# A change to a kernel

A Trainium2 kernel in Tile. Each change is traced through the code before it is run; then its result is given, and at the end why.

## The inputs

From the reference program:

~~~python
D_MODEL = 1024
BATCH = 1
SEQ = 512
DEPTH = 2
N_HEADS = 16
HEAD_DIM = D_MODEL // N_HEADS
D_FF = -(-8 * D_MODEL // (3 * 256)) * 256
N_A_LAYERS = DEPTH // 2
N_B_LAYERS = DEPTH - N_A_LAYERS
BLOCK = 128
ROPE_THETA = 10000.0
NORM_EPS = 1e-6
DILATED_BRANCHES = ((128, 1), (512, 4), (2048, 16))
kernel_name = "yoco_stickbreak_dilated_hybrid"
_drawn_inputs = setup_inputs
def setup_inputs(seed: int = 0) -> dict:
    key = jax.random.key(seed)
    ks = jax.random.split(key, 14)
    d, f = D_MODEL, D_FF
    nrm = lambda k, shape, fan: jax.random.normal(k, shape, jnp.float32) * fan ** -0.5
    gain = lambda k, shape: 1.0 + 0.02 * jax.random.normal(k, shape, jnp.float32)
    return {
        "x": jax.random.normal(ks[0], (BATCH, SEQ, d), jnp.float32),
        "norm_mix": gain(ks[1], (DEPTH, d)),
        "w_qkv_a": nrm(ks[2], (N_A_LAYERS, d, 3 * d), d),
        "w_o_a": nrm(ks[3], (N_A_LAYERS, d, d), d),
        "norm_kv": gain(ks[4], (d,)),
        "w_kv": nrm(ks[5], (d, 2 * d), d),
        "w_q_b": nrm(ks[6], (N_B_LAYERS, d, d), d),
        "w_o_b": nrm(ks[7], (N_B_LAYERS, d, d), d),
        "norm_ffn": gain(ks[8], (DEPTH, d)),
        "w_gate": nrm(ks[9], (DEPTH, d, f), d),
        "w_up": nrm(ks[10], (DEPTH, d, f), d),
        "w_down": nrm(ks[11], (DEPTH, f, d), f),
        "norm_final": gain(ks[12], (d,)),
    }
def setup_inputs(seed=0):
    import zlib
    import numpy as np
    out = dict(_drawn_inputs(seed))
    spreads = {}
    factors = {'norm_mix': 3.496, 'norm_kv': 8.0, 'norm_ffn': 3.107, 'norm_final': 2.889}
    for name, (base, spread) in spreads.items():
        noise = np.random.default_rng([zlib.crc32(name.encode()), seed]).standard_normal(out[name].shape)
        drawn = base * np.exp(spread * noise) if base else spread * noise
        out[name] = __import__('jax').numpy.asarray(drawn.astype(out[name].dtype))
    for name, factor in factors.items():
        out[name] = (out[name] * factor).astype(out[name].dtype)
    return out
~~~

## The kernel

This version passes the check below. Lines that stand in the diff are not repeated here, as marked.

~~~python
import numpy as np
from contextlib import ExitStack, contextmanager
import concourse.bass as bass
import concourse.tile as tile
from concourse import mybir
F = mybir.dt.float32
FR = mybir.dt.float32r
BF = mybir.dt.bfloat16
AF = mybir.ActivationFunctionType
OP = mybir.AluOpType
PSUM = bass.MemoryType.PSUM
D = 1024
S = 512
NH = 16
HD = 64
FF = 2816
NP = NH // 2
NF = FF // 128
EPS = 1e-6
PARTS = [(0, 6), (6, 12), (12, 18), (18, 22)]
NEG = -1.0e30
FILL = (3, 3)
O_ORDER = [(g, q) for g in range(3) for q in range(3)] + [(0, 3), (1, 3), (2, 3)] + [(3, q) for q in range(4)]
G_MIX0, G_MIX1, G_KV, G_FFN0, G_FFN1, G_FIN = (8 * i for i in range(6))
def ffn_order():
    seq = []
    done = 0
    for i, (a, b) in enumerate(PARTS):
        upto = min(b + 2, NF) if i + 1 < len(PARTS) else NF
        for f in range(done, upto):
            seq.append(("gu", f))
        done = upto
        seq.append(("dn", i))
    return seq
def mixer_order():
    return ([("qk", 0), ("v", 0), ("qk", 1), ("v", 1), ("qk", 2), ("qk", 3), ("v", 2), ("qk", 4), ("qk", 5),
             ("v", 3), ("qk", 6), ("qk", 7)] + [("o", g) for g in range(4)])
def raw_list():
    raws = []
    for layer in range(2):
        raws += [(kind, layer, i) for kind, i in mixer_order()]
        for kind, i in ffn_order():
            if kind == "gu":
                raws.append(("gu", layer, i))
            else:
                raws += [("dn", layer, i, n) for n in range(0, 8, 2)]
    return raws
def raw_width(r):
    if r[0] == "dn":
        a, b = PARTS[r[2]]
        return 2 * 128 * (b - a)
    return 2048
def pack_weights(w_qkv_a, w_o_a, w_kv, w_q_b, w_o_b, w_gate, w_up, w_down):
    def cols(m, n):
        k = m.shape[0] // 128
        return m[:, 128 * n:128 * n + 128].reshape(k, 128, 128).transpose(1, 0, 2).reshape(128, -1)
    def block(m, r):
        return m[:, 256 * r[2]:256 * r[2] + 256].reshape(8, 128, 256).transpose(1, 0, 2).reshape(128, -1)
    wq = [w_qkv_a[0][:, :D], w_q_b[0]]
    wk = [w_qkv_a[0][:, D:2 * D], w_kv[:, :D]]
    wv = [w_qkv_a[0][:, 2 * D:], w_kv[:, D:]]
    wo = [w_o_a[0], w_o_b[0]]
    parts = []
# ... lines 64 to 72 stand in the diff
            b = [block(wo[l], (0, 0, g)) for g in range(4)]
            t = [b[g][:, 512 * q:512 * q + 512] for g, q in O_ORDER[4 * r[2]:4 * r[2] + 4]]
        elif r[0] == "gu":
            t = [cols(w_gate[l], r[2]), cols(w_up[l], r[2])]
        else:
            a, b = PARTS[r[2]]
            m = w_down[l][128 * a:128 * b]
            t = [cols(m, r[3]), cols(m, r[3] + 1)]
            if crossed(r):
                h = t[0].shape[1] // 2
                t = [t[0][:, :h], t[1][:, :h], t[0][:, h:], t[1][:, h:]]
        parts.append(np.concatenate(t, axis=1).reshape(-1))
    return np.concatenate(parts)
def crossed(r):
# ... lines 87 to 104 stand in the diff
    sin = np.sin(ang).astype(np.float32).T
    cs = np.concatenate([np.tile(cos, (4, 1)), np.tile(np.concatenate([-sin, sin]), (2, 1))], axis=1)
    return np.ascontiguousarray(cst), np.ascontiguousarray(cs)
class Weights:
    RB = 2
    AHEAD = 3
    def __init__(self, tc, pool, wflat, gains):
        self.tc, self.nc, self.pool, self.w, self.gains = tc, tc.nc, pool, wflat, gains
        self.raws = raw_list()
        self.units = []
        for i, r in enumerate(self.raws):
            n = raw_width(r)
            for j in range(4):
                gain = None
                if r[1] == 1 and r[0] == "qk":
                    gain = ("k", (G_MIX1, G_KV)[j // 2] + 4 * (j % 2))
                elif r[1] == 1 and r[0] == "v":
                    gain = ("v", G_KV + 2 * j)
                self.units.append((i, j * n // 4, n // 4, gain))
        self.offs = np.concatenate([[0], np.cumsum([128 * raw_width(r) for r in self.raws])]).tolist()
        self.rt = {}
        self.wt = {}
        self.nraw = self.nprep = self.nsplit = self.nget = 0
    def load(self, pieces=1):
        i = self.nraw
        if i >= len(self.raws):
            return
        n = raw_width(self.raws[i])
        t = self.pool.tile([128, 2048], F, name="raw", bufs=self.RB)
        m = n // pieces
        def dma(j):
            self.nc.sync.dma_start(t[:, m * j:m * j + m], bass.AP(
                tensor=self.w.tensor, offset=self.w.offset + self.offs[i] + m * j, ap=[[n, 128], [1, m]]))
        self.rt[i] = t
        self.nraw += 1
        if pieces > 1:
            return [lambda j=j: dma(j) for j in range(pieces)]
        dma(0)
    def prep(self):
        u = self.nprep
        if u >= len(self.units):
            return
        i, o, n, gain = self.units[u]
        if i not in self.rt:
            return
        if gain and gain[0] == "k":
            v = self.rt[i][:, o:o + n].rearrange("p (k c) -> p k c", c=128)
            g = self.gains[:, gain[1]:gain[1] + 4]
            self.nc.gpsimd.tensor_mul(v, v, g[:, :, None].to_broadcast([128, 4, 128]))
        self.nprep += 1
    def split(self):
        u = self.nsplit
        nc = self.nc
        i, o, n, gain = self.units[u]
        while self.nraw <= i:
            self.load()
        while self.nprep <= u:
            self.prep()
        v = self.rt[i][:, o:o + n]
        hi = self.pool.tile([128, 512], FR, name="whi", bufs=self.AHEAD + 1)
        lo = self.pool.tile([128, 512], FR, name="wlo", bufs=self.AHEAD + 1)
        if gain and gain[0] == "v":
            for k in range(2):
                g = self.gains[:, gain[1] + k:gain[1] + k + 1]
                c = slice(256 * k, 256 * k + 256)
                nc.scalar.activation(hi[:, c], v[:, c], AF.Copy, scale=g)
                nc.vector.scalar_tensor_tensor(lo[:, c], v[:, c], g, hi[:, c].bitcast(F),
                                               op0=OP.mult, op1=OP.subtract)
        else:
            nc.scalar.activation(hi[:, :n], v, AF.Copy)
            nc.vector.tensor_sub(lo[:, :n], v, hi[:, :n].bitcast(F))
        self.wt[u] = (hi, lo)
        self.nsplit += 1
        if u % 4 == 3:
            self.load()
        self.prep()
        self.prep()
    def get(self, kind):
        u = self.nget
        while self.nsplit <= min(u + self.AHEAD, len(self.units) - 1):
            self.split()
        assert self.raws[self.units[u][0]][0] == kind, (self.raws[self.units[u][0]], kind)
        self.nget += 1
        return self.wt.pop(u)
def trunk(ctx, tc, xT, gains_d, wflat, cst_d, cs_d, outT):
    nc = tc.nc
# ... lines 191 to 197 stand in the diff
    X = sb.tile([128, 8, 2, 512], FR, name="X")
    VO = sb.tile([128, 9, 1024], FR, name="VO")
    R = sb.tile([128, 512], F, name="R")
    ACC = sb.tile([128, 512], F, name="ACC")
# ... lines 202 to 211 stand in the diff
    idf = cst[:, 128:256]
    maskB = cst[:, 256:768]
    W = Weights(tc, sb, wflat, gains)
    def TS():
        return sb.tile([128, 512], F, name="s", bufs=3)
    def T(name, dt=F, k=1):
        shape = [128, 512] if k == 1 else [128, k, 512]
        return rings["pool"].tile(shape, dt, name=name, bufs=rings["n"][name])
    @contextmanager
    def phase(name, n):
        with tc.tile_pool(name=name, bufs=1, reuse_waits="tile") as p:
            rings.update(pool=p, n=n)
            yield
    nz = [0]
    def zb():
        return ps.tile([128, 512], F, name="z", bufs=3)
    def tb():
        return ps.tile([128, 512], F, name="t", bufs=2)
    def zbank():
        nz[0] += 1
        return zb() if (nz[0] - 1) % 5 < 3 else tb()
    def pjbank():
        return ps.tile([128, 512], F, name="pj", bufs=2)
    def avbank():
        return ps.tile([128, 512], F, name="av", bufs=1)
    def mm(out, a, b, start, stop):
        pe.matmul(out, a, b, start=start, stop=stop, skip_group_check=True)
    def mm3(out, wh, wl, xh, xl, start, stop):
        mm(out, wh, xh, start, False)
        mm(out, wh, xl, False, False)
# ... lines 242 to 248 stand in the diff
        sp.dma_start(H[:, c, :], xT[:, c, :])
        if c % 2 == 0:
            first[c // 2]()
# ... lines 252 to 262 stand in the diff
            act.activation(X[:, c, 0, :], h, AF.Copy)
            dve.tensor_sub(X[:, c, 1, :], h, X[:, c, 0, :].bitcast(F))
        else:
            g = gains[:, gain + c:gain + c + 1]
            act.activation(X[:, c, 0, :], h, AF.Copy, scale=g)
            dve.scalar_tensor_tensor(X[:, c, 1, :], h, g, X[:, c, 0, :].bitcast(F),
                                     op0=OP.mult, op1=OP.subtract)
        square_chunk(c, eng)
    SQ = []
    def square_chunk(c, eng, alone=False):
        h = H[:, c, :]
        if alone:
            SQ.append(TS())
            act.activation(SQ[0], h, AF.Square)
        elif c == 0:
            act.activation(ACC, h, AF.Square)
        else:
# ... lines 280 to 286 stand in the diff
            for c in range(4):
                mm(p[:, c:c + 1], t[:, 128 * c:128 * c + 128], ones[:, 0:1], i == 0 and c == 0,
# ... lines 289 to 300 stand in the diff
        q = zbank()
        for c in range(4):
            pe.transpose(q[:, 128 * c:128 * c + 128], rtok[:, c:c + 1].to_broadcast([128, 128]), idf)
        act.activation(R, q, AF.Copy)
    def proj_pieces(done):
        st = {}
        def piece(j):
            if j == 0:
                st["p"] = pjbank()
            if j % 2 == 0:
                st["w"] = W.get("qk")
            wh, wl = st["w"]
            for k in (2 * j, 2 * j + 1):
                c = slice(128 * (k % 4), 128 * (k % 4) + 128)
                mm3(st["p"], wh[:, c], wl[:, c], X[:, k, 0, :], X[:, k, 1, :], k == 0, k == 7)
        return [lambda j=j: piece(j) for j in range(4)], lambda: done(st["p"])
    def split_base(t, scale):
        hl = T("hl", FR, 2)
        if scale == 1.0:
            act.activation(hl[:, 0, :], t, AF.Copy)
            dve.tensor_sub(hl[:, 1, :], t, hl[:, 0, :].bitcast(F))
        else:
            act.activation(hl[:, 0, :], t, AF.Copy, scale=scale)
            dve.scalar_tensor_tensor(hl[:, 1, :], t, scale, hl[:, 0, :].bitcast(F),
                                     op0=OP.mult, op1=OP.subtract)
        return hl
    MOV, STA = {}, {}
    def to_moving(p, hl):
        for i in range(2):
            t = T("mov", FR, 2)
            for j in range(2):
                sp.dma_start(t[64 * j:64 * j + 64].bitcast(F), hl[64 * i:64 * i + 64].bitcast(F))
            MOV[2 * p + i] = t
    def to_stationary(p, hl):
        for i in range(2):
            t = T("sta", FR)
            for j in range(2):
                sp.dma_start(t[64 * j:64 * j + 64, :].bitcast(F), hl[64 * i:64 * i + 64, j, :].bitcast(F))
            STA[2 * p + i] = t
    def scaled(p):
        t = T("tq")
        dve.tensor_mul(t, p, R)
        return t
    def rope(p):
        t0, sw, t1 = T("rp"), T("rp"), T("rp")
        act.activation(t0, p, AF.Copy)
        for g in range(4):
            sp.dma_start(sw[32 * g:32 * g + 32, :], t0[32 * (g ^ 1):32 * (g ^ 1) + 32, :])
        dve.tensor_mul(t1, p, CS[:, 0, :])
# ... lines 350 to 363 stand in the diff
            if j == 0:
                st["b"] = [bank(), bank()]
            if j % 2 == 0:
                st["w"] = W.get("v")
            wh, wl = st["w"]
            w = slice(256 * (j % 2), 256 * (j % 2) + 256)
            for c in range(4):
                x = slice(128 * c, 128 * c + 128)
                out = st["b"][c // 2][:, 256 * (c % 2):256 * (c % 2) + 256]
                mm(out, X[:, j, 0, x], wh[:, w], j == 0 and c % 2 == 0, False)
                mm(out, X[:, j, 0, x], wl[:, w], False, False)
                mm(out, X[:, j, 1, x], wh[:, w], False, j == 7)
        def done():
            for b in range(2):
                t = TS()
                for c in range(2):
                    n = slice(256 * c, 256 * c + 256)
                    act.activation(t[:, n], st["b"][b][:, n], AF.Copy, scale=rtok[:, 2 * b + c:2 * b + c + 1])
                for i in range(2):
                    v = VO[:, vslot(2 * g + i), 512 * b:512 * b + 512].rearrange("p (c e d) -> p c e d", c=2, e=4)
                    src = t.rearrange("p (c i h d) -> p c i h d", c=2, i=2, h=2)[:, :, i]
# ... lines 385 to 395 stand in the diff
        t = T("tf")
        act.activation(t[m], bank[c], AF.Copy)
        dve.tensor_add(ACC[m], bank[m], t[m])
        if i == 1:
# ... lines 400 to 579 stand in the diff
        vslot = lambda p: (slot0 + p) % 9
        oslot = lambda p: (slot0 + 8 + p) % 9
        with phase(f"at{layer}", B_RINGS if layer else A_RINGS):
            def whole(fs_done):
                for f in fs_done[0]:
# ... lines 585 to 591 stand in the diff
            for f in ends:
                f()
            whole(v_pieces(0, vslot, zbank))()
            whole(sta_pieces(layer, 1))()
            n_mov, n_sta = rings["n"]["mov"], rings["n"]["sta"]
            fill = []
            def later(pieces_done, after):
                pieces, done = pieces_done
                fill.extend((-1, f) for f in pieces[:-1])
                fill.append((after, lambda a=pieces[-1], b=done: (a(), b())))
            for kind, i in mixer_order()[2:]:
                if kind == "qk":
                    if i > 1:
                        later(sta_pieces(layer, i), 2 * i + 1 - n_sta)
                    later(mov_pieces(layer, i), 2 * i + 1 - n_mov)
                elif kind == "v":
                    later(v_pieces(i, vslot, pjbank), -1)
            ob = {}
            def o_piece(g, kp, n, bank=None):
                if n == 0:
                    ob[g, "w"] = W.get("o")
                    if kp == 0:
                        ob[g] = [bank(), bank()]
                wh, wl = ob[g, "w"]
                for kk in range(2):
                    k = 2 * kp + kk
                    c = slice(256 * kk + 128 * n, 256 * kk + 128 * n + 128)
                    o = VO[:, oslot(k), :]
                    mm3(ob[g][n], wh[:, c], wl[:, c], o[:, 0:512], o[:, 512:1024], k == 0, k == 7)
                if kp == 3:
                    residual(2 * g + n, ob[g][n])
                    norm_chunk(2 * g + n, gain_next, dve)
            for kp in range(3):
                for n in range(2):
                    fill.append((4 * kp + 5, lambda kp=kp, n=n: o_piece(0, kp, n, pjbank)))
            def filler(z):
                for _ in range(FILL[layer]):
                    if fill and fill[0][0] <= z:
                        fill.pop(0)[1]()
            def then():
                while fill:
                    fill.pop(0)[1]()
# ... lines 634 to 640 stand in the diff
    def ffn(layer, slot0, done):
        gs = {}
        cnt = [slot0]
        def gu(f):
            banks = []
            for j in range(2):
                p = zbank()
                for k in range(8):
                    if k % 4 == 0:
                        wh, wl = W.get("gu")
                    c = slice(128 * (k % 4), 128 * (k % 4) + 128)
# ... lines 652 to 658 stand in the diff
            act.activation(t, t, AF.Silu)
            if f == NF - 1:
                act.activation(nrm[:, 12:13], t[:, 0:1], AF.Sqrt, bias=1.0, scale=0.0)
            pool.tensor_mul(t, t, R)
            dve.tensor_mul(t, t, pu)
            slot = cnt[0] % 9
            cnt[0] += 1
            g = VO[:, slot, :]
            act.activation(g[:, 0:512], t, AF.Copy)
            dve.tensor_sub(g[:, 512:1024], t, g[:, 0:512].bitcast(F))
            gs[f] = g
        def down(i):
            a, b = PARTS[i]
            m = b - a
            last = i == len(PARTS) - 1
            st = {}
            def half(n, j):
                wh, wl = W.get("dn")
                if j == 0:
                    st[n] = pjbank()
                for k in range(j * m // 2, j * m // 2 + m // 2):
                    c = slice(128 * (k - j * m // 2), 128 * (k - j * m // 2) + 128)
                    g = gs[a + k]
                    mm3(st[n], wh[:, c], wl[:, c], g[:, 0:512], g[:, 512:1024], k == 0, k == m - 1)
            order = [(n, j) for n in range(8) for j in range(2)]
            if last:
                order[:4] = [(0, 0), (1, 0), (0, 1), (1, 1)]
            for n, j in order:
                half(n, j)
                if j == 1:
                    residual(n, st[n])
                    if last:
                        done(n)
        for kind, i in ffn_order():
            (gu if kind == "gu" else down)(i)
    for c in range(8):
        norm_chunk(c, G_MIX0, dve)
    sp.dma_start(CS, cs_d.rearrange("p (a n) -> p a n", a=2))
    mixer(0, 0, G_FFN0)
    ffn(0, 0, lambda n: norm_chunk(n, None, dve))
    mixer(1, 4, G_FFN1)
    def last(n):
# ... lines 701 to 707 stand in the diff
def kernel(x, norm_mix, w_qkv_a, w_o_a, norm_kv, w_kv, w_q_b, w_o_b,
           norm_ffn, w_gate, w_up, w_down, norm_final):
    import concourse.bacc as _bacc
    from concourse.bass_utils import run_bass_kernel_spmd as _run
    a = [np.asarray(v) for v in (x, norm_mix, w_qkv_a, w_o_a, norm_kv, w_kv, w_q_b, w_o_b,
                                 norm_ffn, w_gate, w_up, w_down, norm_final)]
    (x, norm_mix, w_qkv_a, w_o_a, norm_kv, w_kv, w_q_b, w_o_b,
     norm_ffn, w_gate, w_up, w_down, norm_final) = a
    cst, cs = shape_constants()
    col = lambda g: g.reshape(8, 128).T
    arrays = {
        "xT": np.ascontiguousarray(x.reshape(S, 8, 128).transpose(2, 1, 0)),
        "gains": np.ascontiguousarray(np.concatenate(
            [col(norm_mix[0]), col(norm_mix[1]), col(norm_kv), col(norm_ffn[0]), col(norm_ffn[1]),
             col(norm_final)], axis=1)),
        "wflat": pack_weights(w_qkv_a, w_o_a, w_kv, w_q_b, w_o_b, w_gate, w_up, w_down),
        "cst": cst,
        "cs": cs,
    }
    nc = _bacc.Bacc("TRN2", target_bir_lowering=False, num_devices=1)
    ins = [nc.dram_tensor(k, v.shape, F, kind="ExternalInput").ap() for k, v in arrays.items()]
    out = nc.dram_tensor("outT", (128, 8, S), F, kind="ExternalOutput").ap()
    with tile.TileContext(nc) as tc, ExitStack() as ctx:
        trunk(ctx, tc, *ins, out)
    r = _run(nc, [arrays], core_ids=[0])
    o = np.asarray(r.results[0]["outT"])
    return np.ascontiguousarray(o.transpose(2, 1, 0).reshape(1, S, D))
~~~

## The check

Each version is built for the chip and then run in the instruction-level simulator with its race detector on. The run must end, and the outputs must be finite and agree with the reference within bounds. A version can fail by a data race, a semaphore race, a deadlock, NaN or inf, wrong values, a read of memory that it has not written, or a refusal by the build. The simulator fills memory that was never written with NaN and refuses most reads of bytes that still belong to an earlier tile. Tile gives a tile its slot at its first write; tiles of one tag take their slots in the order in which the code first writes them, while other ready work may be reordered; a deadlock over slots is found when the kernel is built.

## Change 1, to the kernel above

~~~diff
--- before.py
+++ after.py
@@ -64,9 +64,7 @@
     for r in raw_list():
         l = r[1]
         if r[0] == "qk":
-            t = [cols(wk[l], r[2]), cols(wq[l], r[2])]
-            if l == 1:
-                t = t[::-1]
+            t = [cols(wq[l], r[2]), cols(wk[l], r[2])]
         elif r[0] == "v":
             t = [block(wv[l], r)]
         elif r[0] == "o":
@@ -87,18 +85,16 @@
     return r[0] == "dn" and r[2] == len(PARTS) - 1 and r[3] == 0
 def shape_constants():
     i = np.arange(128)
-    tri = np.where(i[:, None] >= i[None, :], -1.0, 0.0)
     ones = np.ones((128, 128))
     ident = np.eye(128)
-    diag = np.where(i[:, None] >= i[None, :], NEG, 0.0)
-    negd = np.concatenate([np.full((128, 128), NEG), diag], axis=1)
+    diag = np.where(i[None, :] >= i[:, None], NEG, 0.0)
     blocks = []
     for off in (256, 256, 128, 0):
         d = off + i[:, None] - i[None, :]
         c = (d <= 128).astype(np.float64) + (d % 4 == 0) + (d % 16 == 0)
         c = np.where(d >= 0, c, 0.0)
         blocks.append(np.where(c > 0, np.log(np.maximum(c, 1.0)), NEG))
-    cst = np.concatenate([ones, ident] + blocks + [tri, negd], axis=1).astype(np.float32)
+    cst = np.concatenate([ones, ident] + blocks + [diag], axis=1).astype(np.float32)
     inv = np.float32(10000.0) ** (-np.arange(0, HD, 2, dtype=np.float32) / np.float32(HD))
     ang = np.arange(S, dtype=np.float32)[:, None] * inv[None, :]
     cos = np.cos(ang).astype(np.float32).T
@@ -191,7 +187,7 @@
     pe, act, dve, pool, sp = nc.tensor, nc.scalar, nc.vector, nc.gpsimd, nc.sync
     sb = ctx.enter_context(tc.tile_pool(name="sb", bufs=1))
     ps = ctx.enter_context(tc.tile_pool(name="ps", bufs=1, space=PSUM))
-    A_RINGS = {"z": 4, "tw": 2, "tf": 1, "tq": 1, "sh": 4, "sl": 4, "ah": 4, "al": 4, "hl": 1, "mov": 3, "sta": 4}
+    A_RINGS = {"z": 5, "w": 5, "tf": 1, "tq": 2, "ah": 4, "al": 4, "hl": 1, "mov": 4, "sta": 5}
     B_RINGS = {"z": 6, "tf": 1, "rp": 4, "ah": 4, "al": 4, "hl": 2, "mov": 4, "sta": 5}
     rings = {}
     H = sb.tile([128, 8, 512], F, name="H")
@@ -202,10 +198,8 @@
     CS = sb.tile([128, 2, 512], F, name="CS")
     gains = sb.tile([128, 48], F, name="gains")
     cst = sb.tile([128, 6 * 128], F, name="cst")
-    tri = sb.tile([128, 128], FR, name="tri")
-    nones = sb.tile([128, 128], FR, name="nones")
     idb = sb.tile([128, 128], BF, name="idb")
-    negd = sb.tile([128, 256], BF, name="negd")
+    maskA = sb.tile([128, 128], BF, name="maskA")
     rtok = sb.tile([128, 4], F, name="rtok")
     nrm = sb.tile([128, 13], F, name="nrm")
     ones = cst[:, 0:128]
@@ -242,7 +236,8 @@
         mm(out, wl, xh, False, stop)
     def copy_pool(out, in_):
         pool.tensor_scalar(out, in_, 1.0, 1.0, op0=OP.mult, op1=OP.mult)
-    nc.scalar.preload_act_table_set("natural_log_exp_and_others")
+    pool.memset(nrm[:, 12:13], 1.0)
+    act.activation(nrm[:, 12:13], nrm[:, 12:13], AF.Sqrt)
     sp.dma_start(gains, gains_d)
     first = W.load(4)
     for c in range(8):
@@ -252,11 +247,9 @@
     sp.dma_start(cst, cst_d[:, 0:768])
     W.load()
     tmp = TS()
-    sp.dma_start(tmp[:, 0:384], cst_d[:, 768:1152])
-    dve.tensor_copy(tri, tmp[:, 0:128])
-    pool.memset(nones.bitcast(F), -1.0)
+    sp.dma_start(tmp[:, 0:128], cst_d[:, 768:896])
     dve.tensor_copy(idb, idf)
-    dve.tensor_copy(negd, tmp[:, 128:384])
+    dve.tensor_copy(maskA, tmp[:, 0:128])
     def norm_chunk(c, gain, eng):
         h = H[:, c, :]
         if gain is None:
@@ -280,7 +273,7 @@
             t = TS()
             act.activation(t, h, AF.Square)
             eng.tensor_add(ACC, ACC, t)
-    def rstd(logs):
+    def rstd():
         p = zbank()
         sums = [ACC] + SQ
         for i, t in enumerate(sums):
@@ -289,12 +282,8 @@
                    i == len(sums) - 1)
         y, v, a = (nrm[:, 4 * i:4 * i + 4] for i in range(3))
         dve.tensor_scalar(v, p[:, 0:4], 1.0 / D, EPS, op0=OP.mult, op1=OP.add)
-        if logs:
-            act.activation(y, v, AF.Ln)
-            act.activation(y, y, AF.Exp, scale=-0.5)
-        else:
-            act.activation(y, v, AF.Sqrt)
-            dve.reciprocal(y, y)
+        act.activation(y, v, AF.Sqrt)
+        dve.reciprocal(y, y)
         dve.scalar_tensor_tensor(a, y, -0.5, y, op0=OP.mult, op1=OP.mult)
         dve.tensor_mul(v, a, v)
         dve.scalar_tensor_tensor(rtok, v, 1.5, y, op0=OP.add, op1=OP.mult)
@@ -350,14 +339,12 @@
         pool.tensor_mul(sw, sw, CS[:, 1, :])
         dve.tensor_add(t1, t1, sw)
         return t1
+    def position(layer, p):
+        return rope(p) if layer else scaled(p)
     def sta_pieces(layer, p):
-        if layer == 0:
-            return proj_pieces(lambda b: to_stationary(p, split_base(scaled(b), 1.0)))
-        return proj_pieces(lambda b: to_stationary(p, split_base(rope(b), 0.125)))
+        return proj_pieces(lambda b: to_stationary(p, split_base(position(layer, b), 0.125)))
     def mov_pieces(layer, p):
-        if layer == 0:
-            return proj_pieces(lambda b: to_moving(p, split_base(scaled(b), 0.125)))
-        return proj_pieces(lambda b: to_moving(p, split_base(rope(b), 1.0)))
+        return proj_pieces(lambda b: to_moving(p, split_base(position(layer, b), 1.0)))
     def v_pieces(g, vslot, bank):
         st = {}
         def piece(j):
@@ -385,11 +372,6 @@
                     act.activation(v[:, :, 0:4:3], src, AF.Copy)
                     dve.tensor_sub(v[:, :, 1:3], src, v[:, :, 0:4:3].bitcast(F))
         return [lambda j=j: piece(j) for j in range(8)], done
-    def av_unit(bank, v, c, local, wh, wl, o, n, start, stop):
-        lhs = v[:, 256 * c + 128 * local:256 * c + 128 * local + 128]
-        q0 = 512 - n
-        mm(bank[:, q0:512], lhs, wh[:, o:o + n], start, False)
-        mm(bank[:, q0:512], lhs, wl[:, o:o + n], False, stop)
     def fold(h, bank, oslot):
         p, i = divmod(h, 2)
         m, c = (slice(0, 64), slice(64, 128)) if i == 0 else (slice(64, 128), slice(0, 64))
@@ -400,180 +382,102 @@
             o = VO[:, oslot(p), :]
             act.activation(o[:, 0:512], ACC, AF.Copy)
             dve.tensor_sub(o[:, 512:1024], ACC, o[:, 0:512].bitcast(F))
-    def split3(src, n, names, eng):
-        hi = T(names[0], FR)
-        lo = T(names[1], FR)
-        if eng is pool:
-            copy_pool(hi[:, :n], src)
-        else:
-            act.activation(hi[:, :n], src, AF.Copy)
-        dve.tensor_sub(lo[:, :n], src, hi[:, :n].bitcast(F))
+    UNITS = [[(3, 0, 512)], [(2, 0, 384)], [(1, 0, 256), (0, 256, 256)]]
+    def scores(h, u):
+        k, q = MOV[h], STA[h]
+        b = zb()
+        for j, (i, o, n) in enumerate(UNITS[u]):
+            lhs = q[:, 128 * i:128 * i + 128]
+            mm(b[:, o:o + n], lhs, k[:, 0, :n], j == 0, False)
+            mm(b[:, o:o + n], lhs, k[:, 1, :n], False, True)
+        return b
+    def stick_breaking(h, u):
+        b = scores(h, u)
+        n = sum(128 * (i + 1) for i, _, _ in UNITS[u])
+        for i, o, _ in UNITS[u]:
+            mm(b[:, o + 128 * i:o + 128 * i + 128], idb, maskA, False, True)
+        stay, w = T("z"), T("w")
+        act.activation(stay[:, :n], b[:, :n], AF.Sigmoid, scale=-1.0)
+        act.activation(w[:, :n], b[:, :n], AF.Sigmoid)
+        res = {}
+        for i, o, _ in UNITS[u]:
+            e = o + 128 * (i + 1)
+            back = stay[:, o:e][:, ::-1]
+            dve.tensor_tensor_scan(back, back, back, 1.0, OP.mult, OP.bypass)
+            dve.tensor_mul(w[:, o:e - 1], stay[:, o + 1:e], w[:, o:e - 1])
+            res[i] = w[:, o:e]
+        return res
+    def softmax(h, u):
+        b = scores(h, u)
+        t = T("z")
+        st = sb.tile([128, 4, 2], F, name="st", bufs=6)
+        m = len(UNITS[u])
+        res = {}
+        for j, (i, o, _) in enumerate(UNITS[u]):
+            n = 128 * (i + 1)
+            res[i] = t[:, o:o + n]
+            dve.tensor_tensor_reduce(res[i], b[:, o:o + n], maskB[:, 512 - n:512], scale=1.0,
+                                     scalar=-3.0e38, op0=OP.add, op1=OP.max, accum_out=st[:, 0, j:j + 1])
+        dve.tensor_scalar(st[:, 1, :m], st[:, 0, :m], -1.0, None, op0=OP.mult)
+        for j, (i, _, _) in enumerate(UNITS[u]):
+            act.activation(res[i], res[i], AF.Exp, bias=st[:, 1, j:j + 1], accum_out=st[:, 2, j:j + 1])
+        dve.reciprocal(st[:, 3, :m], st[:, 2, :m])
+        for j, (i, _, _) in enumerate(UNITS[u]):
+            pool.tensor_scalar(res[i], res[i], st[:, 3, j:j + 1], 1.0, op0=OP.mult, op1=OP.mult)
+        return res
+    TBLOCKS = [[(3, 3, 128), (2, 2, 256), (3, 2, 384)], [(i, 1, 128 * (i - 1)) for i in (1, 2, 3)],
+               [(i, 0, 128 * i) for i in range(4)]]
+    TCOLS = [(128, 512), (0, 384), (0, 512)]
+    def transposed(pr, u):
+        b = tb()
+        for i, c, o in TBLOCKS[u]:
+            pe.transpose(b[:, o:o + 128], pr[i][:, 128 * c:128 * c + 128], idf)
+        s, e = TCOLS[u]
+        hi, lo = T("ah", FR), T("al", FR)
+        if u == 0:
+            pool.memset(hi[:, 0:128].bitcast(F), 0.0)
+            pool.memset(lo[:, 0:128].bitcast(F), 0.0)
+        act.activation(hi[:, s:e], b[:, s:e], AF.Copy)
+        dve.tensor_sub(lo[:, s:e], b[:, s:e], hi[:, s:e].bitcast(F))
         return hi, lo
-    def attention_a(filler, vslot, oslot, then):
-        AVW = {}
-        def stage_z(h, u):
-            q, k = MOV[h], STA[h]
-            b = zbank()
-            if u == 0:
-                chunks = [(2, 0, 256, 256), (3, 256, 256, 256)]
-            elif u == 1:
-                chunks = [(1, 0, 384, 128)]
-            else:
-                chunks = [(0, 0, 512, 0)]
-            first = True
-            for c, o, n, q0 in chunks:
-                lhs = k[:, 128 * c:128 * c + 128]
-                mm(b[:, o:o + n], lhs, q[:, 0, q0:q0 + n], first, False)
-                mm(b[:, o:o + n], lhs, q[:, 1, q0:q0 + n], False, False)
-                first = False
-                if c == 3:
-                    mm(b[:, o:o + 256], idb, negd, False, True)
-                else:
-                    mm(b[:, o:o + 128], idb, negd[:, 128:256], False, c < 2)
-            n = 384 if u == 1 else 512
-            t = T("z")
-            act.activation(t[:, :n], b[:, :n], AF.Abs)
-            act.activation(t[:, :n], t[:, :n], AF.Exp, scale=-1.0)
-            act.activation(t[:, :n], t[:, :n], AF.Ln, bias=1.0)
-            dve.scalar_tensor_tensor(t[:, :n], b[:, :n], 0.0, t[:, :n], op0=OP.max, op1=OP.add)
-            return (b, n) + split3(t[:, :n], n, ("sh", "sl"), pool)
-        def stage_c(u, s):
-            b, n = s[u][0], s[u][1]
-            if u == 0:
-                terms = [(tri, 0, 0, 256, 0), (nones, 0, 256, 256, 0), (tri, 0, 256, 256, 256)]
-            elif u == 1:
-                terms = [(nones, 0, 0, 256, 128), (nones, 0, 256, 256, 128), (tri, 1, 0, 384, 0)]
-            else:
-                terms = [(nones, 0, 0, 256, 256), (nones, 0, 256, 256, 256), (nones, 1, 0, 384, 128),
-                         (tri, 2, 0, 512, 0)]
-            for j, (m, su, o, w, bo) in enumerate(terms):
-                for part in range(2):
-                    mm(b[:, bo:bo + w], m, s[su][2 + part][:, o:o + w], False,
-                       j == len(terms) - 1 and part == 1)
-            t = T("tw")
-            act.activation(t[:, :n], b[:, :n], AF.Exp)
-            return split3(t[:, :n], n, ("ah", "al"), pool)
-        def av(h, part):
-            w, bank = AVW[h]
-            v = VO[:, vslot(h // 2), :]
-            i = h % 2
-            if part == 0:
-                av_unit(bank, v, 2, i, w[0][0], w[0][1], 0, 256, True, False)
-                av_unit(bank, v, 3, i, w[0][0], w[0][1], 256, 256, False, False)
-            elif part == 1:
-                av_unit(bank, v, 1, i, w[1][0], w[1][1], 0, 384, False, False)
-            else:
-                av_unit(bank, v, 0, i, w[2][0], w[2][1], 0, 512, False, True)
-                fold(h, bank, oslot)
-        SS = {}
-        for h in range(NH + 2):
+    AVBLOCKS = [[(2, 256, 256), (3, 0, 256)], [(1, 0, 384)], [(0, 0, 512)]]
+    def av(h, w, bank, u, vslot, oslot):
+        v = VO[:, vslot(h // 2), :]
+        for j, (c, o, n) in enumerate(AVBLOCKS[u]):
+            lhs = v[:, 256 * c + 128 * (h % 2):256 * c + 128 * (h % 2) + 128]
+            for part in range(2):
+                mm(bank[:, 512 - n:512], lhs, w[u][part][:, o:o + n], u == 0 and j == 0 and part == 0,
+                   u == 2 and part == 1)
+        if u == 2:
+            fold(h, bank, oslot)
+    def attention(layer, filler, vslot, oslot, then):
+        weights = softmax if layer else stick_breaking
+        P = {}
+        for h in range(NH + 1):
+            w = {}
             if h < NH:
-                SS[h] = {0: stage_z(h, 0)}
+                P[h] = weights(h, 0)
             filler(h - 1)
-            if 0 < h <= NH:
-                AVW[h - 1] = {0: stage_c(0, SS[h - 1])}
+            if h:
+                w[0] = transposed(P[h - 1], 0)
             if h < NH:
-                SS[h][1] = stage_z(h, 1)
+                P[h].update(weights(h, 1))
             filler(h - 1)
-            if 0 < h <= NH:
-                AVW[h - 1][1] = stage_c(1, SS[h - 1])
-                AVW[h - 1][2] = stage_c(2, SS[h - 1])
+            if h:
+                w[1] = transposed(P[h - 1], 1)
+                w[2] = transposed(P[h - 1], 2)
             if h < NH:
-                SS[h][2] = stage_z(h, 2)
+                P[h].update(weights(h, 2))
             if h == NH - 1:
                 then()
             filler(h)
-            if 0 < h <= NH:
-                AVW[h - 1] = (AVW[h - 1], avbank())
-                av(h - 1, 0)
-                av(h - 1, 1)
+            if h:
+                bank = avbank()
+                av(h - 1, w, bank, 0, vslot, oslot)
+                av(h - 1, w, bank, 1, vslot, oslot)
             filler(h)
-            if 0 < h <= NH:
-                av(h - 1, 2)
-    def attention_b(filler, vslot, oslot, then):
-        AVW = {}
-        def stage_z(h, u):
-            k, q = MOV[h], STA[h]
-            b = zb()
-            qs = [(3, 0, 512)] if u == 0 else [(2, 0, 384)] if u == 1 else [(0, 0, 256), (1, 256, 256)]
-            first = True
-            for i, o, n in qs:
-                lhs = q[:, 128 * i:128 * i + 128]
-                mm(b[:, o:o + n], lhs, k[:, 0, :n], first, False)
-                mm(b[:, o:o + n], lhs, k[:, 1, :n], False, True)
-                first = False
-            t = T("z")
-            st = sb.tile([128, 4, 2], F, name="st", bufs=6)
-            to = 0
-            res = {}
-            for j, (i, o, n) in enumerate(qs):
-                n = 128 * (i + 1)
-                dve.tensor_tensor_reduce(t[:, to:to + n], b[:, o:o + n], maskB[:, 512 - n:512], scale=1.0,
-                                         scalar=-3.0e38, op0=OP.add, op1=OP.max, accum_out=st[:, 0, j:j + 1])
-                res[i] = (t, to, n)
-                to += n
-            m = len(qs)
-            dve.tensor_scalar(st[:, 1, :m], st[:, 0, :m], -1.0, None, op0=OP.mult)
-            for j, (i, o, n) in enumerate(qs):
-                p, to, n = res[i]
-                act.activation(p[:, to:to + n], p[:, to:to + n], AF.Exp, bias=st[:, 1, j:j + 1],
-                               accum_out=st[:, 2, j:j + 1])
-            dve.reciprocal(st[:, 3, :m], st[:, 2, :m])
-            for j, (i, o, n) in enumerate(qs):
-                p, to, n = res[i]
-                pool.tensor_scalar(p[:, to:to + n], p[:, to:to + n], st[:, 3, j:j + 1], 1.0,
-                                   op0=OP.mult, op1=OP.mult)
-            return res
-        def stage_t(pr, u):
-            b = tb()
-            if u == 0:
-                blocks = [(2, 2, 0), (3, 2, 128), (3, 3, 256)]
-            elif u == 1:
-                blocks = [(i, 1, 128 * (i - 1)) for i in (1, 2, 3)]
-            else:
-                blocks = [(i, 0, 128 * i) for i in range(4)]
-            for i, c, o in blocks:
-                p, to, n = pr[i]
-                pe.transpose(b[:, o:o + 128], p[:, to + 128 * c:to + 128 * c + 128], idf)
-            n = 512 if u == 2 else 384
-            return split3(b[:, :n], n, ("ah", "al"), act)
-        def av(h, part):
-            w, bank = AVW[h]
-            v = VO[:, vslot(h // 2), :]
-            i = h % 2
-            if part == 0:
-                av_unit(bank, v, 2, i, w[0][0], w[0][1], 0, 256, True, False)
-                av_unit(bank, v, 3, i, w[0][0], w[0][1], 256, 128, False, False)
-            elif part == 1:
-                av_unit(bank, v, 1, i, w[1][0], w[1][1], 0, 384, False, False)
-            else:
-                av_unit(bank, v, 0, i, w[2][0], w[2][1], 0, 512, False, True)
-                fold(h, bank, oslot)
-        PR = {}
-        for h in range(NH + 2):
-            if h < NH:
-                PR[h] = stage_z(h, 0)
-            filler(h - 1)
-            if 0 < h <= NH:
-                AVW[h - 1] = {0: stage_t(PR[h - 1], 0)}
-            if h < NH:
-                PR[h].update(stage_z(h, 1))
-            filler(h - 1)
-            if 0 < h <= NH:
-                AVW[h - 1][1] = stage_t(PR[h - 1], 1)
-                AVW[h - 1][2] = stage_t(PR[h - 1], 2)
-            if h < NH:
-                PR[h].update(stage_z(h, 2))
-            if h == NH - 1:
-                then()
-            filler(h)
-            if 0 < h <= NH:
-                AVW[h - 1] = (AVW[h - 1], avbank())
-                av(h - 1, 0)
-                av(h - 1, 1)
-            filler(h)
-            if 0 < h <= NH:
-                av(h - 1, 2)
+            if h:
+                av(h - 1, w, bank, 2, vslot, oslot)
     def residual(n, p):
         dve.tensor_add(H[:, n, :], H[:, n, :], p)
     def mixer(layer, slot0, gain_next):
@@ -585,7 +489,7 @@
                     f()
                 return fs_done[1]
             ends = [whole(sta_pieces(layer, 0)), whole(mov_pieces(layer, 0))]
-            rstd(layer == 0)
+            rstd()
             if layer == 1:
                 dve.tensor_mul(CS[:, 0, :], CS[:, 0, :], R)
                 pool.tensor_mul(CS[:, 1, :], CS[:, 1, :], R)
@@ -634,7 +538,7 @@
                 for kp in range(3):
                     for n in range(2):
                         o_piece(1, kp, n, zbank)
-            (attention_a if layer == 0 else attention_b)(filler, vslot, oslot, then)
+            attention(layer, filler, vslot, oslot, then)
             for g, kp in O_ORDER[6:]:
                 for n in range(2):
                     o_piece(g, kp, n, zbank if g == 2 else pjbank)
@@ -652,7 +556,7 @@
                     mm3(p, wh[:, c], wl[:, c], X[:, k, 0, :], X[:, k, 1, :], k == 0, k == 7)
                 banks.append(p)
             if f == 0:
-                rstd(layer == 0)
+                rstd()
             pg, pu = banks
             t = TS()
             dve.tensor_mul(t, pg, R)
@@ -701,7 +605,7 @@
         square_chunk(n, dve, n == 7)
         act.activation(H[:, n, :], H[:, n, :], AF.Copy, scale=gains[:, G_FIN + n:G_FIN + n + 1])
     ffn(1, 4, last)
-    rstd(False)
+    rstd()
     for n in range(8):
         (pool if n in (1, 4) else dve).tensor_mul(H[:, n, :], H[:, n, :], R)
         sp.dma_start(outT[:, n, :], H[:, n, :])
~~~

### Trace

1. Hunks in order.
 - `pack_weights`: raw "qk" is `[wq, wk]` in both layers.
 - `shape_constants`: one [128,128] `diag`; `cst` has 896 columns.
 - Rings: `A_RINGS` gets z 5, w 5, tq 2, mov 4, sta 5; sh, sl and tw go.
 - Tiles: `tri`, `nones`, `negd` go; `maskA` (BF) comes.
 - Preload: replaced by a memset and a Sqrt on `nrm[:, 12:13]`.
 - Constant load: `tmp[:, 0:128]` from columns 768:896.
 - `rstd()`: Sqrt and reciprocal only.
 - `sta_pieces`/`mov_pieces`: queries stationary at 0.125, keys moving, both layers.
 - Attention: one `attention` with `stick_breaking` or `softmax`, `scores` on `zb()`, `transposed` on `tb()`, `av` on `avbank()`. Layer 0 no longer calls `zbank()` per unit.
 - Call sites follow.

2. Weights order. A "qk" raw has four units; `sta_pieces` gets units 0 and 1, `mov_pieces` units 2 and 3. With `[wq, wk]` the stationary side holds queries. In layer 1 the gains are `(G_MIX1, G_KV)[j // 2]`, so units 0 and 1 carry the mixing gain and 2 and 3 the KV gain, which matches. The old layer 1 order was the same after `t[::-1]`.

3. Constants. ones 128 + ident 128 + 4·128 + diag 128 = 896; `cst_d[:, 0:768]` and `cst_d[:, 768:896]` cover them. `maskA` is written by `dve.tensor_copy(maskA, tmp[:, 0:128])` after its DMA. With queries on rows and keys on columns, `i[None, :] >= i[:, None]` puts NEG at key ≥ query, the strict mask that the old `diag` had with roles exchanged. The memset of `nrm[:, 12:13]` precedes the in-place Sqrt; `rstd` uses columns 0:12 only.

4. Scores, by hand. u=0: (3,0,512) starts the bank, mask at 384:512. u=1: (2,0,384), mask at 256:384. u=2: (1,0,256) with start, then (0,256,256) without. The Trainium skill's PSUM page says that the start clears bits of the whole bank, so columns 256:512 overwrite first and add second. Masks go to 128:256 and 256:384, whose bits are set, so they add. `n` is 512, 384, 384, and every column read is written.

5. The scan. `back` runs over `stay[:, o:e]` backwards, state starting at 1.0, so `stay[j]` becomes the product over keys ≥ j, masked keys giving 1. Then `w[j]` takes `stay[j+1]`. Column e-1 is left alone; it is key 128(i+1)-1, masked for every query of chunk i, so sigmoid of about -1e30 gives 0. Values are right if `OP.bypass` passes the first result. Whether a `::-1` slice is accepted by the builder is not printed; some doubt remains there.

6. Transposes. u=0 writes b[128:512] as (3,3), (2,2), (3,2); hi and lo 0:128 are zeroed. `av` takes key chunk 2 at 256:512 (queries 2, 3) and key chunk 3 at 0:256 (zeros for query 2, then (3,3)), both into bank 256:512. u=1 fills bank 128:512, u=2 the whole. Only the first matmul starts. The shapes close.

7. SBUF rings. `w` is live for 3 tiles of head h-1 plus 2 of head h: 5 slots. Tile 3h+2 needs the slot of one of the three tiles of h-1; take 3h-3, unit 0 of h-1. Its readers are `transposed(P[h-1], 0)`, plus 1 and 2 for their own units, all issued before `weights(h, 2)`. ah and al hold 3 until `av`, of 4. No cycle there.

8. PSUM rings. Tags: z 3, t 2, pj 2, av 1. Question: attention takes `tb()` for every transpose, while `then()` opens `ob[1] = [bank(), bank()]` from `zbank` and keeps both until kp 3, after attention. `zbank` picks `zb() if (nz[0] - 1) % 5 < 3 else tb()`, so the count decides the tag, and the change removed 48 calls from layer 0 (three `stage_z` per head). The count needs to be run.

9. Layer 0, new code. `rstd` calls `zbank` twice (indices 0, 1); `v_pieces(0, vslot, zbank)` twice (2, 3). Other v pieces and o group 0 use `pjbank`; attention has no call. `then()` at h=15: indices 4 and 5. 4%5=4 gives t, 5%5=0 gives z. One t bank stays free, so `transposed(P[15], 0..2)` at h=16 goes through one slot in turn. The o group 2 takes 6 and 7 (z, z); group 3 uses pj. Layer 0 finishes with nz = 8.

10. FFN 0. `gu` takes two per f: 22·2 = 44. `rstd()` at f=0 takes 2. `down` uses pj. nz = 54.

11. Layer 1. `rstd` takes 54, 55; `v_pieces(0, ...)` takes 56, 57. Then `then()` takes 58 and 59: 58%5=3 and 59%5=4. Both are t banks.
 The passing code had 48 more: indices 106 and 107, residues 1 and 2, both z, which nobody needed after the last scores.

12. Follow it. At h=15 `then()` is called after `weights(15, 2)` and after all transposes of head 14. `o_piece(1, 0, n)` first writes the two t banks; `o_piece(1, 1..2, n)` accumulate there. Readers come only in `if kp == 3: residual(2 * g + n, ob[g][n])`, reached from `O_ORDER[6:]`, after `attention` returns. At h=16, `transposed(P[15], 0)` calls `tb()`: both slots belong to `ob[1]`. For release, `o_piece(1, 3)` must run with k = 6 and 7, reading `VO[:, oslot(7), :]`. That is written by `fold(15, ...)`, which needs `av(15, ...)`, which needs the hi and lo of `transposed(P[15], ...)`, which needs a t bank. The cycle is closed.

13. Can another schedule avoid it? Tiles of one tag are first written in code order, so the transposes of head 15 cannot take t slots ahead of `ob[1]`. And the banks of `ob[1]` cannot be freed before head 15. Could a hidden line change the count? The excerpt and the hunks together show every `zbank` call between `rstd` in `mixer(0)` and `then()` in `mixer(1)`: lines 585 to 591, 634 to 640 and 652 to 658 appear as hunk context. Helpers there (`rope`, `fold`, `split_base`, `norm_chunk`) use SBUF tiles only. The count stands.

14. Weighing. Arithmetic, masks and SBUF rings appear sound. The slot cycle over tag "t" in layer 1 follows on every schedule and is found when the kernel is built. A refusal of the reversed slice or of the scan's operands would come earlier, but nothing printed supports one. The forecast is a deadlock over PSUM slots in the second mixer's last head.

Verdict before the run: it deadlocks (chance of passing: 5 in 100).

### Result

The version deadlocked.

~~~text
DeadlockException: Deadlock detected!
Tile t_8245 (needed by I-8246, InstMatmult from kernel.py::434) is waiting for a slot of tag 't' (without tag= or offset=, a tile's tag is its name) of pool 'ps' (bufs=2); all of that tag's slots are held by t_8185, t_8186.
Tile whi_8364 (needed by I-8366, InstActivation from kernel.py::170) is waiting for a slot of tag 'whi' (without tag= or offset=, a tile's tag is its name) of pool 'sb' (bufs=4); all of that tag's slots are held by whi_8286, whi_8304, whi_8320, whi_8338.
Tile raw_8424 (needed by I-8425, InstDMACopy from kernel.py::132) is waiting for a slot of tag 'raw' (without tag= or offset=, a tile's tag is its name) of pool 'sb' (bufs=2); all of that tag's slots are held by raw_8203, raw_8324.
Tile pj_8426 (needed by I-8428, InstMatmult from kernel.py::232) is waiting for a slot of tag 'pj' (without tag= or offset=, a tile's tag is its name) of pool 'ps' (bufs=2); all of that tag's slots are held by pj_7835, pj_7836.
If the tiles on a line above must be live at the same time, raise bufs= for their tag or give some of them another tag.
  line 634, in kernel: with tile.TileContext(nc) as tc, ExitStack() as ctx:
~~~

## Trying a fix

Steps 11 and 12 found it: `t_8185` and `t_8186` are `ob[1]`; `t_8245` is `transposed(P[15], 0)`. The `whi`, `raw` and `pj` lines follow. A repair needs `zb` for group 1 and `tb` for group 2, since recounted `zbank` residues 1 and 2 would want four z banks.

~~~diff
--- before.py
+++ after.py
@@ -538,9 +538,9 @@
                 for kp in range(3):
                     for n in range(2):
-                        o_piece(1, kp, n, zbank)
+                        o_piece(1, kp, n, zb)
             attention(layer, filler, vslot, oslot, then)
             for g, kp in O_ORDER[6:]:
                 for n in range(2):
-                    o_piece(g, kp, n, zbank if g == 2 else pjbank)
+                    o_piece(g, kp, n, tb if g == 2 else pjbank)
     def ffn(layer, slot0, done):
         gs = {}
~~~

After head 15's last scores nothing in attention needs `z`, so group 1 can hold two of three slots while both `t` slots serve the transposes. Group 2 then takes the two free `t` slots. Four consecutive `zbank` calls never need more than three `z` or two `t`, so `rstd` beside `gu` still fits. Both phase rings total 36 units of 512 columns. What remains is values: the reversed in-place scan and the sigmoid weights have not yet been run. Chance of passing: 84 in 100.

The patched version passed the check.

The run confirms that the build now orders every instruction and that the values agree, which settles the scan and sigmoid doubts; the patched version was not run on a chip. The patch cures the fault for the check. It gives up the counted choice of tag for both groups: group 1's tiles now wait for `z` slots, and group 2's for `t` slots. The words "A repair needs" above are too strict: by the slot count, one `z` and one `t` bank would also do for group 2. The two edits ran together, so neither is proven alone. No other printed `zbank` call needs mending.

## Why change 1 failed

The rule that decides the case stands with the check: tiles of one tag are first written in code order, and a slot cycle is found at build. `zbank()` hides that rule, since a running count picks the tag, and a change to one layer's calls moves the tags of the next.

Before the change, the three calls per head in layer 0 left `then()` in layer 1 on two `z` banks, which no later score needs. That was luck of the count. The patch names the tag instead.

On a chip. The build stops while the instructions are being ordered, so no program exists and nothing reaches a chip.

The trace in hindsight. The trace's forecast was right. Steps 8 to 12 decided it, and their counts hold.

Step 7 is false at "plus 1 and 2 for their own units": `TBLOCKS` puts chunk 3, which is unit 0's tile, in all three transposes. All three still precede `weights(h, 2)`, so its conclusion holds. Step 13's "use SBUF tiles only" is false: `fold` reads `bank[c]` and `rope` reads its PSUM operand `p`; they merely take no new bank.

The doubt on the `::-1` slice and on `OP.bypass` is settled: the patched version leaves both alone and passed.

To carry over. When a change adds or removes calls to a helper that picks a tag by a running count, recount it at every later call that holds its tiles across other users of those tags, in later layers too.
